# A change to a kernel

A Trainium2 kernel in Tile. Each change is traced through the code before it is run; then its result is given, and at the end why.

## The inputs

From the reference program:

~~~python
D_MODEL = 2048
BATCH = 1
SEQ = 512
DEPTH = 1
HEAD_DIM = 64
D_MIX = D_MODEL
SWA_HEADS = D_MIX // (2 * HEAD_DIM)
SWA_KV_HEADS = SWA_HEADS // 4
SB_HEADS = D_MIX // (2 * HEAD_DIM)
GQA_GROUP = SWA_HEADS // SWA_KV_HEADS
WINDOW = 128
BLOCK = 128
N_BUCKETS = 32
MAX_DISTANCE = 128
D_FF = 4 * D_MODEL
EPS = 1e-6
SWA_Q_W = SWA_HEADS * HEAD_DIM
SWA_KV_W = SWA_KV_HEADS * HEAD_DIM
SB_W = SB_HEADS * HEAD_DIM
D_IN = SWA_Q_W + 2 * SWA_KV_W + 3 * SB_W
D_CAT = SWA_Q_W + SB_W
kernel_name = "hymba_swa_sink_stickbreaking_sqrelu"
_drawn_inputs = setup_inputs
def setup_inputs(seed: int = 0) -> dict:
    key = jax.random.key(seed)
    ks = jax.random.split(key, 13)
    f32 = jnp.float32
    x = jax.random.normal(ks[0], (BATCH, SEQ, D_MODEL), f32)
    norm_attn_g = 1.0 + 0.02 * jax.random.normal(ks[1], (DEPTH, D_MODEL), f32)
    w_in = jax.random.normal(ks[2], (DEPTH, D_MODEL, D_IN), f32) * D_MODEL ** -0.5
    q_norm_g = 1.0 + 0.02 * jax.random.normal(ks[3], (DEPTH, HEAD_DIM), f32)
    k_norm_g = 1.0 + 0.02 * jax.random.normal(ks[4], (DEPTH, HEAD_DIM), f32)
    sinks = 0.5 * jax.random.normal(ks[5], (DEPTH, SWA_HEADS), f32)
    rel_bias = 0.5 * jax.random.normal(ks[6], (N_BUCKETS, SWA_HEADS), f32)
    swa_out_g = 1.0 + 0.02 * jax.random.normal(ks[7], (DEPTH, SWA_Q_W), f32)
    sb_out_g = 1.0 + 0.02 * jax.random.normal(ks[8], (DEPTH, SB_W), f32)
    w_out = jax.random.normal(ks[9], (DEPTH, D_CAT, D_MODEL), f32) * D_CAT ** -0.5
    norm_mlp_g = 1.0 + 0.02 * jax.random.normal(ks[10], (DEPTH, D_MODEL), f32)
    w_up = jax.random.normal(ks[11], (DEPTH, D_MODEL, D_FF), f32) * D_MODEL ** -0.5
    w_down = jax.random.normal(ks[12], (DEPTH, D_FF, D_MODEL), f32) * D_FF ** -0.5
    return {"x": x, "norm_attn_g": norm_attn_g, "w_in": w_in, "q_norm_g": q_norm_g,
            "k_norm_g": k_norm_g, "sinks": sinks, "rel_bias": rel_bias,
            "swa_out_g": swa_out_g, "sb_out_g": sb_out_g, "w_out": w_out,
            "norm_mlp_g": norm_mlp_g, "w_up": w_up, "w_down": w_down}
def setup_inputs(seed=0):
    import zlib
    import numpy as np
    out = dict(_drawn_inputs(seed))
    spreads = {}
    factors = {'q_norm_g': 4.68,
     'k_norm_g': 5.938,
     'sinks': 31.144,
     'swa_out_g': 76.833,
     'sb_out_g': 80.678,
     'norm_mlp_g': 14.3}
    for name, (base, spread) in spreads.items():
        noise = np.random.default_rng([zlib.crc32(name.encode()), seed]).standard_normal(out[name].shape)
        drawn = base * np.exp(spread * noise) if base else spread * noise
        out[name] = __import__('jax').numpy.asarray(drawn.astype(out[name].dtype))
    for name, factor in factors.items():
        out[name] = (out[name] * factor).astype(out[name].dtype)
    return out
~~~

## The kernel

This version passes the check below. Parts that the changes do not touch are left out, as marked.

~~~python
import math
from collections import deque
from contextlib import ExitStack
from functools import partial
import numpy as np
import concourse.bass as bass
import concourse.tile as tile
from concourse import mybir
from concourse._compat import with_exitstack
F32 = mybir.dt.float32
F32R = mybir.dt.float32r
AF = mybir.ActivationFunctionType
ALU = mybir.AluOpType
AX = mybir.AxisListType
PSUM = bass.MemoryType.PSUM
DRAM = bass.MemoryType.DRAM
P = 128
T = 512
NT = T // P
D = 2048
KD = D // P
DFF = 8192
# ... lines 23 to 27 left out
EPS = 1e-6
# ... lines 29 to 32 left out
LN_SCALE = 2.0 ** -44
# ... lines 34 to 37 left out
    large = max_exact + (np.log(ratio) / math.log(128 / max_exact) * (NB - max_exact)).astype(np.int32)
    bucket = np.where(d < max_exact, d, np.minimum(large, NB - 1))
    e = np.zeros((NB + 1, RV), np.float32)
    for i in range(RV):
        dist = 255 - i
        if 0 <= dist < P:
            e[bucket[dist], i] = 1.0
        else:
            e[NB, i] = NEG
    return e
@with_exitstack
def hymba_layer(ctx: ExitStack, tc: tile.TileContext, x, norm_attn_g, w_in, q_norm_g, k_norm_g,
                sinks, rel_bias, swa_out_g, sb_out_g, w_out, norm_mlp_g, w_up, w_down, sel, eye, out):
    nc = tc.nc
    x, out = x[0], out[0]
    w_in, w_out, w_up, w_down = w_in[0], w_out[0], w_up[0], w_down[0]
    nc.scalar.preload_act_table_set("natural_log_exp_and_others")
# ... lines 55 to 70 stand in the diff
        nc.scalar.copy(out=hi, in_=st)
        nc.vector.tensor_tensor(out=lo, in0=st, in1=hi.bitcast(F32), op=ALU.subtract)
    def wchunk(load, name, perm=None):
        st = wst.tile([P, 2, 512], F32, tag="st", name=f"st_{name}")
        load(st)
        hi = whl.tile([P, 2, 512], F32R, tag="hi", name=f"hi_{name}")
        lo = whl.tile([P, 2, 512], F32R, tag="lo", name=f"lo_{name}")
        if perm is None:
            split(st, hi, lo)
        else:
            src, dst = perm
            for kk in range(2):
                s, h, l = src(st[:, kk]), dst(hi[:, kk]), dst(lo[:, kk])
                nc.scalar.copy(out=h, in_=s)
                nc.vector.tensor_tensor(out=l, in0=s, in1=h.bitcast(F32), op=ALU.subtract)
        return hi, lo
    def cols(w, c0):
        v = w.rearrange("(k p) c -> p k c", p=P)
        return lambda c: (lambda st: nc.sync.dma_start(out=st, in_=v[:, 2 * c:2 * c + 2, c0:c0 + 512]))
    def mm3(ps, a, b, first, last):
        (ah, al), (bh, bl) = a, b
        nc.tensor.matmul(ps, ah, bh, start=first, stop=False)
        nc.tensor.matmul(ps, ah, bl, start=False, stop=False)
        nc.tensor.matmul(ps, al, bh, start=False, stop=last)
    ident = const.tile([P, P], F32, name="ident")
    nc.scalar.dma_start(out=ident, in_=eye)
    NG = 50
    gT = const.tile([P, NG], F32, name="gT")
    gin = wk.tile([16, P], F32, tag="wb", name="gin")
    nc.scalar.dma_start(out=gin, in_=norm_attn_g.rearrange("o (k p) -> (o k) p", p=P))
    xv = x.rearrange("(t p) c -> p t c", p=P)
    ss1 = const.tile([P, NT, 4], F32, name="ss1")
    hT = []
    kv_src = cols(w_in, O1)
    def xblock(n):
        xb = wtp.tile([P, NT, 512], F32, tag="wt", name=f"xb{n}")
        if n == 0:
            nc.sync.dma_start(out=xb[:, :, 0:256], in_=xv[:, :, 0:256])
            kv_parts.append(wchunk(kv_src(0), "kv0"))
            nc.sync.dma_start(out=xb[:, :, 256:512], in_=xv[:, :, 256:512])
        else:
            nc.sync.dma_start(out=xb, in_=xv[:, :, n * 512:(n + 1) * 512])
        return xb
    def xpose(n, xb):
        for kk in range(4):
            k = 4 * n + kk
# ... lines 117 to 123 stand in the diff
            hT.append(h)
    def xsquares(n, xb):
        for t in range(NT):
            junk = wk.tile([P, 512], F32, tag="wd", name=f"jx{n}_{t}")
            nc.scalar.activation(out=junk, in_=xb[:, t], func=AF.Square, accum_out=ss1[:, t, n:n + 1])
    kv_parts = []
    gps = bank("gps")
    nc.tensor.transpose(gps[:, 0:16], gin, ident[0:16, 0:16])
    nc.vector.tensor_copy(out=gT[:, 0:16], in_=gps[:, 0:16])
    xbs = [xblock(0)]
    ps_kv = [pp.tile([P, 512], F32, tag="pp", name=f"ps_kv{m}") for m in range(4)]
    def kv_products(n, parts):
        for cc, (hi, lo) in enumerate(parts):
            for m in range(4):
                ms = slice(m * P, (m + 1) * P)
                for kk in range(2):
                    k = 4 * n + 2 * cc + kk
                    mm3(ps_kv[m], (hi[:, kk, ms], lo[:, kk, ms]), (hT[k][:, 0], hT[k][:, 1]), k == 0, k == KD - 1)
    for n in range(4):
        if n:
            kv_parts = [wchunk(kv_src(2 * n), f"kv{2 * n}")]
        if n + 1 < 4:
            xbs.append(xblock(n + 1))
        kv_parts.append(wchunk(kv_src(2 * n + 1), f"kv{2 * n + 1}"))
# ... lines 148 to 151 left out
    graw = wk.tile([NG, P], F32, tag="wa", name="graw")
# ... lines 153 to 159 left out
    gps2 = bank("gps2")
    nc.tensor.transpose(gps2[:, 0:NG], graw, ident[0:NG, 0:NG])
    nc.vector.tensor_copy(out=gT[:, 16:NG], in_=gps2[:, 16:NG])
    nc.vector.tensor_scalar(out=gT[:, 48:49], in0=gT[:, 48:49], scalar1=0.125, scalar2=None, op0=ALU.mult)
    lnb = const.tile([P, 1], F32, name="lnb")
    nc.vector.memset(lnb, 0.5 * math.log(LN_SCALE))
    epsb = const.tile([P, 1], F32, name="epsb")
    nc.vector.memset(epsb, EPS * LN_SCALE)
    c15 = const.tile([P, 1], F32, name="c15")
    nc.vector.memset(c15, 1.5)
    ones2 = const.tile([P, 2], F32, name="ones2")
    nc.vector.memset(ones2, 1.0)
    bo32 = wk.tile([P, P], F32, tag="wb", name="bo32")
# ... lines 173 to 175 left out
    bo = const.tile([P, P], F32R, name="bo")
    nc.vector.tensor_copy(out=bo, in_=bo32)
    def rsqrt(ms, y, t1):
        nc.scalar.activation(out=y, in_=ms, func=AF.Ln, scale=LN_SCALE)
        nc.scalar.activation(out=y, in_=y, func=AF.Exp, scale=-0.5, bias=lnb)
        nc.scalar.square(out=t1, in_=y)
        nc.vector.tensor_tensor(out=t1, in0=ms, in1=t1, op=ALU.mult)
        nc.vector.tensor_scalar(out=t1, in0=t1, scalar1=-0.5, scalar2=1.5, op0=ALU.mult, op1=ALU.add)
        nc.vector.tensor_tensor(out=y, in0=y, in1=t1, op=ALU.mult)
    def rnorm(sums, n, r, name):
        ms = sm.tile([P, NT], F32, tag="ms", name=f"ms_{name}")
        t1 = sm.tile([P, NT], F32, tag="t1", name=f"t1_{name}")
        nc.vector.tensor_scalar(out=ms, in0=sums, scalar1=1.0 / n, scalar2=EPS, op0=ALU.mult, op1=ALU.add)
        rsqrt(ms, r, t1)
    def spread(r, dst, name):
        ps = bank(f"sp_{name}")
        for t in range(NT):
            nc.tensor.transpose(ps[:, t * P:(t + 1) * P], r[:, t:t + 1].broadcast_to([P, P]), ident)
        nc.vector.tensor_copy(out=dst, in_=ps)
    r1 = const.tile([P, NT], F32, name="r1")
# ... lines 196 to 202 stand in the diff
    nc.scalar.dma_start(out=sel_sb, in_=sel)
    rb = const.tile([NB + 1, NH], F32, name="rb")
    nc.vector.memset(rb, 1.0)
    nc.scalar.dma_start(out=rb[0:NB], in_=rel_bias)
    sink = const.tile([P, NH], F32, name="sink")
    nc.scalar.dma_start(out=sink, in_=sinks.broadcast_to([P, NH]))
    bps = bank("bps")
    nc.tensor.matmul(bps[0:NH, 0:RV], rb, sel_sb, start=True, stop=True)
    rv = wk.tile([NH, RV], F32, tag="we", name="rv")
    nc.vector.tensor_copy(out=rv, in_=bps[0:NH, 0:RV])
    skew = dram.tile([NH, P, RV], F32, name="skew")
    nc.scalar.dma_start(out=skew, in_=rv.rearrange("h (o i) -> h o i", o=1).broadcast_to([NH, P, RV]))
    def bias_ap(h):
        a = skew[h]
        return bass.AP(tensor=a.tensor, offset=a.offset + P - 1, ap=[[RV - 1, P], [1, 2 * P]])
    chains, units, flight, clock = [], deque(), deque(), [0]
    def enqueue(pair_units):
        for u in pair_units:
            units.append((clock[0] + LAG, u))
    def pump():
        clock[0] += 1
        chains[:] = [g for g in chains if next(g, None) is not None]
        if clock[0] % 2:
            begun = bool(units) and units[0][0] <= clock[0]
            if begun:
                begin, end = units.popleft()[1]
                begin()
                flight.append(end)
            flight.append(None) if not begun and flight else None
        elif len(flight) > 1:
            end = flight.popleft()
            if flight[0] is None:
                flight.clear()
            end()
# ... lines 237 to 239 left out
    def group_T(src, name, evac, perm=None, after=None):
        ps = [pp.tile([P, 512], F32, tag="pp", name=f"ps_{name}{m}") for m in range(4)]
        for c in range(KD // 2):
            hi, lo = wchunk(src(c), f"{name}{c}", perm)
            for m in range(4):
                ms = slice(m * P, (m + 1) * P)
                for kk in range(2):
                    k = 2 * c + kk
                    mm3(ps[m], (hi[:, kk, ms], lo[:, kk, ms]), (hT[k][:, 0], hT[k][:, 1]),
                        k == 0, k == KD - 1)
# ... lines 250 to 253 left out
        return [evac(m, ps[m]) for m in range(4)]
    def hilo(src, o):
        nc.scalar.copy(out=o[:, 0], in_=src)
        nc.gpsimd.tensor_tensor(out=o[:, 1], in0=src, in1=o[:, 0].bitcast(F32), op=ALU.subtract)
    def evacuated(ps, by, name):
        f = wk.tile([P, T], F32, tag="nf", bufs=4, name=f"f_{name}")
        nc.vector.scalar_tensor_tensor(out=f, in0=ps, scalar=by, in1=rbc, op0=ALU.mult, op1=ALU.mult)
        return f
    def normed(ps, gcol, name):
        qf = evacuated(ps, 1.0, name)
        o = qkp.tile([P, 2, T], F32R, tag="qk", name=f"hl_{name}")
        def chain():
            sq = wk.tile([P, T], F32, tag="wb", name=f"sq_{name}")
            nc.scalar.square(out=sq, in_=qf)
            sh = wk.tile([P, T], F32R, tag="wc", name=f"sh_{name}")
            nc.scalar.copy(out=sh, in_=sq)
            sl = wk.tile([P, T], F32R, tag="wd", name=f"sl_{name}")
            nc.vector.tensor_tensor(out=sl, in0=sq, in1=sh.bitcast(F32), op=ALU.subtract)
            for _ in range(CHAIN):
                yield True
            mp = bank(f"mp_{name}")
            nc.tensor.matmul(mp, bo, sh, start=True, stop=False)
            nc.tensor.matmul(mp, bo, sl, start=False, stop=True)
            y = wk.tile([P, T], F32, tag="wc", name=f"y_{name}")
            t1 = wk.tile([P, T], F32, tag="wd", name=f"qt_{name}")
            nc.scalar.activation(out=y, in_=mp, func=AF.Ln, scale=LN_SCALE, bias=epsb)
            nc.scalar.activation(out=y, in_=y, func=AF.Exp, scale=-0.5, bias=lnb)
            nc.scalar.square(out=t1, in_=y)
            nc.vector.scalar_tensor_tensor(out=t1, in0=mp, scalar=EPS, in1=t1, op0=ALU.add, op1=ALU.mult)
            nc.scalar.activation(out=t1, in_=t1, func=AF.Identity, scale=-0.5, bias=c15)
            nc.vector.scalar_tensor_tensor(out=qf, in0=qf, scalar=gT[:, gcol:gcol + 1], in1=y,
                                           op0=ALU.mult, op1=ALU.mult)
            nc.vector.tensor_tensor(out=qf, in0=qf, in1=t1, op=ALU.mult)
            hilo(qf, o)
        g = chain()
        next(g)
        chains.append(g)
        return o
    def scaled(ps, by, name):
        f = evacuated(ps, by, name)
        o = qkp.tile([P, 2, T], F32R, tag="qk", name=f"hl_{name}")
# ... lines 295 to 301 stand in the diff
        else:
            sq = wk.tile([P, T], F32, tag="we", name=f"osq{branch}_{c}")
            nc.scalar.square(out=sq, in_=av)
            nc.gpsimd.tensor_tensor(out=S[branch], in0=S[branch], in1=sq, op=ALU.add)
        if keep:
            return parts(av, branch, c)
        o = wk.tile([P, T], F32, tag="we", name=f"o{branch}_{c}")
        nc.scalar.copy(out=o, in_=av)
        nc.sync.dma_start(out=oscr[8 * branch + c], in_=o)
# ... lines 311 to 317 stand in the diff
        return o
    def fetch(branch, c):
        f = wk.tile([P, T], F32, tag="we", name=f"of{branch}_{c}")
        nc.sync.dma_start(out=f, in_=oscr[8 * branch + c])
        return parts(f, branch, c)
    def kv_evac(m, ps):
        if m < 2:
            return normed(ps, 49, f"k{m}")
        return evacuated(ps, 1.0, f"v{m}")
    kT0, kT1, vf0, vf1 = [kv_evac(m, ps_kv[m]) for m in range(4)]
    kT = [kT0, kT1]
    va = [vp.tile([P, KVW], F32, tag="v", name=f"va{t}") for t in range(NT)]
    def va_turn():
        yield True
        for t in range(NT):
            tr = bank(f"vt{t}")
            for m, f in enumerate((vf0, vf1)):
                nc.tensor.transpose(tr[:, m * P:(m + 1) * P], f[:, t * P:(t + 1) * P], ident)
            nc.vector.tensor_copy(out=va[t], in_=tr[:, 0:KVW])
    chains.append(va_turn())
    def swa_pair(g, m, q, turned):
# ... lines 339 to 341 left out
        bias = []
        def load_bias():
            bias.append(wk.tile([P, 2, 2 * P], F32, tag="bias", name=f"bias{c}"))
            for s in range(2):
                nc.sync.dma_start(out=bias[0][:, s], in_=bias_ap(heads[s]))
        prs_of = {}
        def scores(hf):
            sc = [bank(f"sc{c}_{hf}{s}") for s in range(2)]
            for nn in range(2):
# ... lines 351 to 353 left out
                for a, b in ((0, 0), (0, 1), (1, 0)):
                    for s in range(2):
                        rows = slice(s * DH, (s + 1) * DH)
# ... lines 357 to 360 left out
        def softmax(hf, sc):
            prs = []
            bt = bias[0]
            for s in range(2):
                h = heads[s]
                pr = wk.tile([P, 2, 256], F32, tag=("wa", "wb")[s], name=f"pr{c}_{hf}{s}")
                scv = sc[s].rearrange("p (n k) -> p n k", n=2)
                if hf == 0:
                    nc.gpsimd.memset(pr[:, 0, 0:P], NEG)
                    nc.vector.tensor_tensor(out=pr[:, 0, P:], in0=scv[:, 0, P:], in1=bt[:, s, P:], op=ALU.add)
                    nc.vector.tensor_tensor(out=pr[:, 1], in0=scv[:, 1], in1=bt[:, s], op=ALU.add)
                else:
                    nc.vector.tensor_tensor(out=pr, in0=scv,
                                            in1=bt[:, s:s + 1].broadcast_to([P, 2, 256]), op=ALU.add)
                mx = sm.tile([P, 2], F32, tag="mx", name=f"mx{c}_{hf}{s}")
                nc.vector.tensor_reduce(out=mx, in_=pr, axis=AX.X, op=ALU.max)
                nm = sm.tile([P, 2], F32, tag="nm", name=f"nm{c}_{hf}{s}")
                nc.vector.tensor_scalar(out=nm, in0=mx, scalar1=sink[:, h:h + 1], scalar2=-1.0,
                                        op0=ALU.max, op1=ALU.mult)
# ... lines 380 to 392 left out
        def turn(hf, prs):
            b0 = 1 if hf == 0 else 0
            f0 = 0 if hf == 0 else 3 * P
            for s in range(2):
                tr = bank(f"ptr{c}_{hf}{s}")
# ... lines 398 to 405 left out
        def end(hf):
# ... lines 407 to 429 left out
    def v_group(o):
        ps = [pp.tile([P, 512], F32, tag="pp", name=f"ps_v{o}{t}") for t in range(NT)]
        src = cols(w_in, O5 + 512 * o)
        for c in range(KD // 2):
            hi, lo = wchunk(src(c), f"v{o}_{c}")
            for t in range(NT):
                ts = slice(t * P, (t + 1) * P)
# ... lines 437 to 447 left out
    def sb_pair(c, q, k, vs, keep):
# ... lines 449 to 458 left out
        def weights(i, sc):
# ... lines 460 to 462 left out
            for s in range(2):
# ... lines 464 to 472 left out
                nc.vector.tensor_tensor_scan(out=a[:, ::-1], data0=ones2[:, 0:1].broadcast_to([P, w]),
                                             data1=b[:, ::-1], initial=0.0, op0=ALU.mult, op1=ALU.add)
                nc.vector.tensor_tensor(out=b, in0=z, in1=a, op=ALU.subtract)
                nc.gpsimd.affine_select(out=b[:, dg], in_=b[:, dg], pattern=[[-1, P]], compare_op=ALU.is_gt,
                                        fill=NEG, base=0, channel_multiplier=1)
                nc.scalar.activation(out=b, in_=b, func=AF.Exp)
                ws.append(b)
            return ws
        def turn(i, ws):
            w = (i + 1) * P
            for s in range(2):
                tr = bank(f"wtr{c}_{i}{s}")
                for j in range(i + 1):
                    nc.tensor.transpose(tr[:, j * P:(j + 1) * P], ws[s][:, j * P:(j + 1) * P], ident)
                nc.vector.tensor_copy(out=wt[s][:, 0:i + 1, i * P:w],
                                      in_=tr[:, 0:w].rearrange("p (j q) -> p j q", q=P))
        def begin(i):
            ws_of[i] = weights(i, scores(i))
        def end(i):
            if i == 0:
                wt.extend(wtp.tile([P, 4, 512], F32, tag="wt", name=f"wt{c}_{s}") for s in range(2))
            turn(i, ws_of.pop(i))
            if i < 3:
                return
            av = bank(f"bv{c}")
# ... lines 498 to 504 left out
            if o is not None:
                ohl[1, c] = o
        return [(partial(begin, i), partial(end, i)) for i in range(4)]
    ohl = {}
    def fetch_a(c):
        if c:
            ohl[0, c - 1] = fetch(0, c - 1)
    qkv = w_in[:, O3:O5].rearrange("(k p) (s c) -> p k s c", p=P, s=2)
    for o in range(2):
        vs = v_group(o)
        for hq in range(2):
            qd = 2 * o + hq
            def src(c, qd=qd):
                def load(st):
                    for kk in range(2):
                        nc.sync.dma_start(out=st[:, kk].rearrange("p (s c) -> p s c", s=2),
                                          in_=qkv[:, 2 * c + kk, :, qd * 256:(qd + 1) * 256])
                return load
            q0, q1, k0, k1 = group_T(src, f"qk{qd}_",
                                     lambda m, ps, qd=qd: scaled(ps, 0.125 if m < 2 else 1.0, f"b{qd}{m}"),
                                     after=fetch_a if qd == 3 else None)
            for pr, (q, k) in enumerate(((q0, k0), (q1, k1))):
                c = 2 * qd + pr
                enqueue(sb_pair(c, q, k, vs, keep=(qd == 3)))
    def branch_scale(b):
        ps = bank(f"rs{b}")
        for t in range(NT):
            nc.tensor.matmul(ps[:, 2 * t:2 * t + 2], S[b][:, t * P:(t + 1) * P], ones2, start=True, stop=True)
        r = const.tile([P, NT], F32, name=f"rb{b}")
        rnorm(ps[:, 0:2 * NT].rearrange("p (t o) -> p t o", o=2)[:, :, 0], QW, r, f"b{b}")
# ... lines 535 to 541 stand in the diff
                nc.sync.dma_start(out=st, in_=wo[:, 8 * b + 2 * c2:8 * b + 2 * c2 + 2, n * 512:(n + 1) * 512])
            hi, lo = wchunk(load, f"o{b}{n}{c2}")
            if ahead:
                ahead(c2)
            for t in range(NT):
                ts = slice(t * P, (t + 1) * P)
                for kk in range(2):
                    c = 2 * c2 + kk
                    oc = ohl[b, c]
# ... lines 551 to 556 stand in the diff
        def ahead(c2):
            for c in (2 * c2, 2 * c2 + 1):
                if (b, c) not in ohl:
                    ohl[b, c] = fetch(b, c)
        return ahead
    ra = branch_scale(0)
    def evac_a(n, t, ps):
        xs = wk.tile([P, 512], F32, tag="bias", name=f"xs{n}{t}")
        nc.sync.dma_start(out=xs, in_=xv[:, t, n * 512:(n + 1) * 512])
        nc.vector.scalar_tensor_tensor(out=xs, in0=ps, scalar=ra[:, t:t + 1], in1=xs, op0=ALU.mult, op1=ALU.add)
        nc.sync.dma_start(out=ascr[n, :, t], in_=xs)
    for n in range(4):
        out_group(0, n, evac_a, fetch_two(0) if n == 0 else fetch_two(1) if n == 3 else None)
# ... lines 570 to 655 stand in the diff
    given["eye"] = np.eye(P, dtype=np.float32)
    for name, a in given.items():
        arrays[f"in_{name}"] = a
        args.append(nc.dram_tensor(f"in_{name}", a.shape, mybir.dt.from_np(a.dtype), kind="ExternalInput").ap())
    args.append(nc.dram_tensor("out_0", (1, T, D), F32, kind="ExternalOutput").ap())
    with tile.TileContext(nc) as tc:
        hymba_layer(tc, *args)
    r = run_bass_kernel_spmd(nc, [arrays], core_ids=[0])
    return r.results[0]["out_0"]
~~~

## The check

Each version is built for the chip and then run in the instruction-level simulator with its race detector on. The run must end, and the outputs must be finite and agree with the reference within bounds. A version can fail by a data race, a semaphore race, a deadlock, NaN or inf, wrong values, a read of memory that it has not written, or a refusal by the build. The simulator fills memory that was never written with NaN and refuses most reads of bytes that still belong to an earlier tile. Tile gives a tile its slot at its first write; tiles of one tag take their slots in the order in which the code first writes them, while other ready work may be reordered; a deadlock over slots is found when the kernel is built.

## Change 1, to the kernel above

~~~diff
--- before.py
+++ after.py
@@ -55,16 +55,18 @@
     const = ctx.enter_context(tc.tile_pool(name="const", bufs=1))
     dram = ctx.enter_context(tc.tile_pool(name="dram", bufs=1, space=DRAM))
     wst = ctx.enter_context(tc.tile_pool(name="wst", bufs=4))
-    whl = ctx.enter_context(tc.tile_pool(name="whl", bufs=3))
-    big = ctx.enter_context(tc.tile_pool(name="big", bufs=KD))
+    whl = ctx.enter_context(tc.tile_pool(name="whl", bufs=4))
+    sm = ctx.enter_context(tc.tile_pool(name="sm", bufs=4))
     pp = ctx.enter_context(tc.tile_pool(name="pp", bufs=4, space=PSUM))
     pa = ctx.enter_context(tc.tile_pool(name="pa", bufs=4, space=PSUM))
-    sm = ctx.enter_context(tc.tile_pool(name="sm", bufs=4))
-    attn = ExitStack()
-    qkp = attn.enter_context(tc.tile_pool(name="qkp", bufs=7))
-    vp = attn.enter_context(tc.tile_pool(name="vp", bufs=8))
-    wtp = attn.enter_context(tc.tile_pool(name="wtp", bufs=2))
-    wk = attn.enter_context(tc.tile_pool(name="wk", bufs=2))
+    odd, even, attn = ExitStack(), ExitStack(), ExitStack()
+    big = {1: odd.enter_context(tc.tile_pool(name="big1", bufs=KD // 2)),
+           0: even.enter_context(tc.tile_pool(name="big0", bufs=KD // 2))}
+    once = attn.enter_context(tc.tile_pool(name="once", bufs=1, side="right"))
+    qkp = attn.enter_context(tc.tile_pool(name="qkp", bufs=7, side="right"))
+    vp = attn.enter_context(tc.tile_pool(name="vp", bufs=8, side="right"))
+    wtp = attn.enter_context(tc.tile_pool(name="wtp", bufs=2, side="right"))
+    wk = attn.enter_context(tc.tile_pool(name="wk", bufs=2, side="right"))
     def bank(name):
         return pa.tile([P, 512], F32, tag="pa", name=name)
     def split(st, hi, lo):
@@ -117,7 +119,7 @@
             tr = bank(f"xt{k}")
             for t in range(NT):
                 nc.tensor.transpose(tr[:, t * P:(t + 1) * P], xb[:, t, kk * P:(kk + 1) * P], ident)
-            h = big.tile([P, 2, T], F32R, tag="big", name=f"hT{k}")
+            h = big[k % 2].tile([P, 2, T], F32R, tag="big", name=f"hT{k}")
             nc.scalar.mul(out=h[:, 0], in_=tr, mul=gT[:, k:k + 1])
             nc.vector.scalar_tensor_tensor(out=h[:, 1], in0=tr, scalar=gT[:, k:k + 1],
                                            in1=h[:, 0].bitcast(F32), op0=ALU.mult, op1=ALU.subtract)
@@ -196,7 +198,7 @@
     r1s = sm.tile([P, NT], F32, tag="rs", name="r1s")
     nc.vector.tensor_reduce(out=r1s, in_=ss1, axis=AX.X, op=ALU.add)
     rnorm(r1s, D, r1, "r1")
-    rbc = const.tile([P, T], F32, name="rbc")
+    rbc = once.tile([P, T], F32, name="rbc")
     spread(r1, rbc, "r1")
     kv_products(3, kv_parts)
     sel_sb = wk.tile([NB + 1, RV], F32, tag="wc", name="sel_sb")
@@ -295,7 +297,7 @@
         hilo(f, o)
         return o
     oscr = dram.tile([2 * 8, P, T], F32, name="oscr")
-    S = [const.tile([P, T], F32, name=f"S{b}") for b in range(2)]
+    S = [once.tile([P, T], F32, name=f"S{b}") for b in range(2)]
     def finish_o(av, branch, c, keep=False):
         if c == 0:
             nc.scalar.square(out=S[branch], in_=av)
@@ -311,7 +313,7 @@
         return None
     def parts(src, branch, c):
         g = gT[:, 32 + 8 * branch + c:33 + 8 * branch + c]
-        o = big.tile([P, 2, T], F32R, tag="big", name=f"ohl{branch}_{c}")
+        o = big[branch].tile([P, 2, T], F32R, tag="big", name=f"ohl{branch}_{c}")
         nc.scalar.mul(out=o[:, 0], in_=src, mul=g)
         nc.vector.scalar_tensor_tensor(out=o[:, 1], in0=src, scalar=g, in1=o[:, 0].bitcast(F32),
                                        op0=ALU.mult, op1=ALU.subtract)
@@ -535,7 +537,7 @@
         return r
     wo = w_out.rearrange("(k p) n -> p k n", p=P)
     ascr = dram.tile([4, P, NT, 512], F32, name="ascr")
-    def out_group(b, n, evac, ahead=None):
+    def out_group(b, n, evac, ahead=None, between=None):
         ps = [pp.tile([P, 512], F32, tag="pp", name=f"ps_o{b}{n}{t}") for t in range(NT)]
         for c2 in range(4):
             def load(st, c2=c2):
@@ -551,6 +553,8 @@
                     mm3(ps[t], (oc[:, 0, ts], oc[:, 1, ts]), (hi[:, kk], lo[:, kk]), c == 0, c == 7)
                 if t % 2:
                     pump()
+            if between and c2 in (1, 2):
+                between(c2 - 1)
         for t in range(NT):
             evac(n, t, ps[t])
     def fetch_two(b):
@@ -570,86 +574,319 @@
     drain()
     rb_ = branch_scale(1)
     attn.close()
-    mp = ctx.enter_context(tc.tile_pool(name="mp", bufs=1))
-    ap = ctx.enter_context(tc.tile_pool(name="ap", bufs=8))
-    mw = ctx.enter_context(tc.tile_pool(name="mw", bufs=2))
-    x2 = [[mp.tile([P, 512], F32, name=f"x2_{n}{t}") for t in range(NT)] for n in range(4)]
-    ss2 = mp.tile([P, NT, 4], F32, name="ss2")
-    h2 = []
+    even.close()
+    HP = T // 2
+    KP = KD // 2
+    G = DFF // 256
+    x2scr = dram.tile([4, P, NT, 512], F32, name="x2scr")
+    ss2 = const.tile([P, NT, 4], F32, name="ss2")
+    rp = const.tile([P, NT], F32, name="rp")
+    hp = []
+    mlp = ExitStack()
+    tail = ExitStack()
+    for k in range(6):
+        hp.append(mlp.enter_context(tc.tile_pool(name=f"h2_{k}", bufs=1, side="right")))
+    sp = mlp.enter_context(tc.tile_pool(name="sp", bufs=2, side="right"))
+    xw = tail.enter_context(tc.tile_pool(name="xw", bufs=4, side="right"))
+    h2 = {}
+    xts = {}
     def evac_b(n, t, ps):
-        xt = x2[n][t]
+        xt = xw.tile([P, 512], F32, tag="xt", name=f"x2_{n}{t}")
         nc.sync.dma_start(out=xt, in_=ascr[n, :, t])
         nc.vector.scalar_tensor_tensor(out=xt, in0=ps, scalar=rb_[:, t:t + 1], in1=xt, op0=ALU.mult, op1=ALU.add)
-        junk = mw.tile([P, 512], F32, tag="junk", name=f"j2{n}{t}")
+        nc.sync.dma_start(out=x2scr[n, :, t], in_=xt)
+        junk = xw.tile([P, 512], F32, tag="junk", bufs=2, name=f"j2{n}{t}")
         nc.scalar.activation(out=junk, in_=xt, func=AF.Square, accum_out=ss2[:, t, n:n + 1])
+        xts[n, t] = xt
+        if n == 0:
+            if t < NT - 1:
+                return
+            ms = sm.tile([P, NT], F32, tag="ms", name="ms_rp")
+            nc.vector.tensor_scalar(out=ms, in0=ss2[:, :, 0], scalar1=1.0 / 512, scalar2=EPS,
+                                    op0=ALU.mult, op1=ALU.add)
+            nc.scalar.activation(out=rp, in_=ms, func=AF.Ln, scale=LN_SCALE)
+            nc.scalar.activation(out=rp, in_=rp, func=AF.Exp, scale=-0.5, bias=lnb)
+        for tt in range(NT) if n == 0 else (t,):
+            xs = xw.tile([P, 512], F32, tag="xs", bufs=8, name=f"xs2_{n}{tt}")
+            nc.scalar.mul(out=xs, in_=xts[n, tt], mul=rp[:, tt:tt + 1])
+            xts[n, tt] = xs
+    def turn_x2(n, kk, banks):
+        k = 2 * n + kk
+        hq = xw.tile([P, 8, HP], F32, tag="hq", bufs=2, name=f"hq{k}")
+        for r in range(2):
+            tr = banks.tile([P, 512], F32, tag="pa" if banks is pa else "pp", name=f"x2t{k}{r}")
+            c0 = (2 * kk + r) * P
+            for t in range(NT):
+                nc.tensor.transpose(tr[:, t * P:(t + 1) * P], xts[n, t][:, c0:c0 + P], ident)
+            g = gT[:, 16 + 2 * k + r:17 + 2 * k + r]
+            nc.scalar.mul(out=hq[:, 0::7] if r == 0 else hq[:, 1:3],
+                          in_=tr.rearrange("p (b t) -> p b t", b=2), mul=g)
+        for o, a, b in ((3, 7, 0), (4, 2, 3), (5, 2, 7), (6, 1, 4)):
+            nc.vector.tensor_tensor(out=hq[:, o], in0=hq[:, a], in1=hq[:, b], op=ALU.subtract)
+        hi = hp[k].tile([P, 7, HP], F32R, name=f"h2h{k}")
+        lo = hp[k].tile([P, 7, HP], F32R, name=f"h2l{k}")
+        split(hq[:, 0:7], hi, lo)
+        h2[k] = hi, lo
+    wu = w_up.rearrange("(k p) c -> p k c", p=P)
+    raws, sums, parts_u = {}, {}, {}
+    def u_load(i):
+        if i < G * KP // 2:
+            g, c = divmod(i, KP // 2)
+            st = wst.tile([P, 4, 256], F32, tag="st", name=f"st_u{i}")
+            nc.sync.dma_start(out=st, in_=wu[:, 4 * c:4 * c + 4, g * 256:(g + 1) * 256])
+            raws[i] = st.rearrange("p (a k) (r c) -> p a (k r) c", a=2, r=2)
+    def u_sums(i):
+        if i < G * KP // 2:
+            w = raws[i]
+            s_ = sp.tile([P, 2, 4, P], F32, tag="s", name=f"s_u{i}")
+            for o, a, b, op in ((s_[:, :, 0], w[:, :, 0], w[:, :, 2], ALU.add),
+                                (s_[:, :, 2], w[:, :, 1], w[:, :, 0], ALU.subtract),
+                                (s_[:, :, 1], s_[:, :, 0], w[:, :, 1], ALU.subtract),
+                                (s_[:, :, 3], w[:, :, 3], s_[:, :, 1], ALU.subtract)):
+                nc.gpsimd.tensor_tensor(out=o, in0=a, in1=b, op=op)
+            sums[i] = s_
+    def u_split(i):
+        if i < G * KP:
+            w, s_ = raws[i // 2][:, i % 2], sums[i // 2][:, i % 2]
+            hi = whl.tile([P, 7, P], F32R, tag="hi", name=f"hi_u{i}")
+            lo = whl.tile([P, 7, P], F32R, tag="lo", name=f"lo_u{i}")
+            split(w[:, 1:4], hi[:, 0:3], lo[:, 0:3])
+            split(s_, hi[:, 3:7], lo[:, 3:7])
+            parts_u[i] = hi, lo
+    U_PRODUCTS = ((0, 0, 0, 0), (2, 1, 1, 0), (1, 6, 3, 1), (3, 3, 2, 0), (5, 5, 2, 1), (4, 4, 1, 1), (6, 2, 3, 0))
+    def u_products(i, ps):
+        g, k = divmod(i, KP)
+        (wh, wl), (hh, hl) = parts_u.pop(i), h2[k]
+        begun = set()
+        for a, b, n, half in U_PRODUCTS:
+            o = ps[n][:, half * HP:(half + 1) * HP]
+            first = k == 0 and n not in begun
+            begun.add(n)
+            nc.tensor.matmul(o, wh[:, a], hh[:, b], start=first, stop=False, skip_group_check=True)
+            nc.tensor.matmul(o, wh[:, a], hl[:, b], start=False, stop=False, skip_group_check=True)
+            nc.tensor.matmul(o, wl[:, a], hh[:, b], start=False, stop=(k == KP - 1), skip_group_check=True)
+    ac = [dram.tile([7, P, 2, 4, HP], F32, name=f"ac{c}") for c in range(G // 4)]
+    def u_finish(g, ps, ew):
+        w, x_, y, z = [b.rearrange("p (h t) -> p h t", h=2) for b in ps]
+        p1 = ew.tile([P, HP], F32, tag="p1", name=f"p1_{g}")
+        e = ew.tile([P, 5, HP], F32, tag="e", name=f"e{g}")
+        u = ew.tile([P, 2, HP], F32, tag="u", name=f"u{g}")
+        nc.scalar.copy(out=p1, in_=w[:, 0])
+        nc.vector.tensor_tensor(out=e[:, 1::3], in0=p1.rearrange("p (o t) -> p o t", o=1).broadcast_to([P, 2, HP]),
+                                in1=x_, op=ALU.add)
+        yield
+        nc.vector.tensor_tensor(out=u, in0=e[:, 4:5].broadcast_to([P, 2, HP]), in1=y, op=ALU.add)
+        yield
+        nc.vector.tensor_tensor(out=e[:, 0:4:2], in0=u, in1=z, op=ALU.add)
+        nc.vector.tensor_tensor(out=e[:, 3], in0=u[:, 1], in1=y[:, 0], op=ALU.add)
+        a = ew.tile([P, 8, HP], F32, tag="a", name=f"a{g}")
+        nc.scalar.activation(out=a[:, 0:4], in_=e[:, 0:4], func=AF.Relu)
+        yield
+        nc.scalar.square(out=a[:, 0:4], in_=a[:, 0:4])
+        yield
+        nc.vector.tensor_tensor(out=a[:, 4], in0=a[:, 0], in1=a[:, 3], op=ALU.add)
+        nc.vector.tensor_tensor(out=a[:, 5], in0=a[:, 4], in1=a[:, 1], op=ALU.subtract)
+        yield
+        nc.vector.tensor_tensor(out=a[:, 6], in0=a[:, 1], in1=a[:, 0], op=ALU.subtract)
+        nc.vector.tensor_tensor(out=a[:, 7], in0=a[:, 2], in1=a[:, 5], op=ALU.subtract)
+        ah = ew.tile([P, 7, HP], F32R, tag="ah", name=f"ah{g}")
+        al = ew.tile([P, 7, HP], F32R, tag="al", name=f"al{g}")
+        nc.scalar.copy(out=ah, in_=a[:, 1:8])
+        yield
+        nc.vector.tensor_tensor(out=al, in0=a[:, 1:8], in1=ah.bitcast(F32), op=ALU.subtract)
+        yield
+        for half, part in enumerate((ah, al)):
+            nc.sync.dma_start(out=ac[g // 4][:, :, half, g % 4].rearrange("i p t -> p i t"), in_=part.bitcast(F32))
+        yield
+    def u_step(i, ps, finishing):
+        if i % 2 == 0:
+            u_load(i // 2 + 4)
+            u_sums(i // 2 + 2)
+        u_split(i + 2)
+        u_products(i, ps)
+        if finishing is not None:
+            next(finishing, None)
+    def u_begin(c2):
+        if c2 == 3:
+            for i in range(4):
+                u_load(i)
+            u_sums(0)
+            u_split(0)
+            u_sums(1)
     for n in range(4):
-        out_group(1, n, evac_b)
-        for kk in range(4):
-            k = 4 * n + kk
-            tr = bank(f"x2t{k}")
-            for t in range(NT):
-                nc.tensor.transpose(tr[:, t * P:(t + 1) * P], x2[n][t][:, kk * P:(kk + 1) * P], ident)
-            h = big.tile([P, 2, T], F32R, tag="big", name=f"h2{k}")
-            g = gT[:, 16 + k:17 + k]
-            nc.scalar.mul(out=h[:, 0], in_=tr, mul=g)
-            nc.vector.scalar_tensor_tensor(out=h[:, 1], in0=tr, scalar=g, in1=h[:, 0].bitcast(F32),
-                                           op0=ALU.mult, op1=ALU.subtract)
-            h2.append(h)
-    r2 = mp.tile([P, 16], F32, name="r2")[:, 0:NT]
-    r2s = sm.tile([P, NT], F32, tag="rs", name="r2s")
-    nc.vector.tensor_reduce(out=r2s, in_=ss2, axis=AX.X, op=ALU.add)
-    rnorm(r2s, D, r2, "r2")
-    r2bc = mp.tile([P, T], F32, name="r2bc")
-    spread(r2, r2bc, "r2")
-    def up(f):
-        ps = [pp.tile([P, 512], F32, tag="pp", name=f"ps_u{f}{m}") for m in range(4)]
-        src = cols(w_up, 512 * f)
-        for c in range(KD // 2):
-            hi, lo = wchunk(src(c), f"u{f}_{c}")
-            for m in range(4):
-                ms = slice(m * P, (m + 1) * P)
-                for kk in range(2):
-                    k = 2 * c + kk
-                    mm3(ps[m], (hi[:, kk, ms], lo[:, kk, ms]), (h2[k][:, 0], h2[k][:, 1]), k == 0, k == KD - 1)
-        acts = []
-        for m in range(4):
-            u = mw.tile([P, T], F32, tag="u", name=f"u{f}{m}")
-            nc.vector.scalar_tensor_tensor(out=u, in0=ps[m], scalar=0.0, in1=r2bc, op0=ALU.max, op1=ALU.mult)
-            nc.scalar.square(out=u, in_=u)
-            a = ap.tile([P, 2, T], F32R, tag="a", name=f"a{f}{m}")
-            split(u, a[:, 0], a[:, 1])
-            acts.append(a)
-        return acts
-    wd = w_down.rearrange("(k p) n -> p k n", p=P)
-    def down(f, acts):
-        for n in range(4):
-            ps = [bank(f"ps_d{f}{n}{t}") for t in range(NT)]
-            for c in range(2):
-                hi, lo = wchunk(lambda st: nc.sync.dma_start(
-                    out=st, in_=wd[:, 4 * f + 2 * c:4 * f + 2 * c + 2, n * 512:(n + 1) * 512]), f"d{f}{n}{c}")
-                for t in range(NT):
-                    ts = slice(t * P, (t + 1) * P)
+        out_group(1, n, evac_b, ahead=u_begin if n == 3 else None,
+                  between=None if n == 0 else lambda kk, n=n: turn_x2(n - 1, kk, pa))
+    u_split(1)
+    odd.close()
+    left = ExitStack()
+    hp.extend(left.enter_context(tc.tile_pool(name=f"h2_{k}", bufs=1)) for k in (6, 7))
+    def u_banks(g):
+        pool, tag = ((pa, "pa"), (pp, "pp"))[g % 2]
+        return [pool.tile([P, 512], F32, tag=tag, name=f"ps_u{g}{m}") for m in range(4)]
+    ps = u_banks(0)
+    for i in range(KP):
+        if i in (3, 4):
+            turn_x2(3, i - 3, pp)
+        u_step(i, ps, None)
+    q2 = const.tile([P, NT], F32, name="q2")
+    ms2 = sm.tile([P, NT], F32, tag="ms", name="ms_2")
+    nc.vector.tensor_reduce(out=q2, in_=ss2, axis=AX.X, op=ALU.add)
+    nc.vector.tensor_scalar(out=ms2, in0=q2, scalar1=1.0 / D, scalar2=EPS, op0=ALU.mult, op1=ALU.add)
+    for _ in range(2):
+        nc.vector.tensor_tensor(out=ms2, in0=ms2, in1=rp, op=ALU.mult)
+    nc.vector.reciprocal(out=q2, in_=ms2)
+    tail.close()
+    ew = left.enter_context(tc.tile_pool(name="ew", bufs=1))
+    for g in range(1, G):
+        finishing = u_finish(g - 1, ps, ew)
+        ps = u_banks(g)
+        for i in range(g * KP, (g + 1) * KP):
+            u_step(i, ps, finishing)
+    finishing = u_finish(G - 1, ps, ew)
+    mlp.close()
+    NC = G // 4
+    rw = ctx.enter_context(tc.tile_pool(name="rw", bufs=6, side="right", reuse_waits="tile"))
+    t3 = ctx.enter_context(tc.tile_pool(name="t3", bufs=2, side="right", reuse_waits="tile"))
+    ab = ctx.enter_context(tc.tile_pool(name="ab", bufs=7, side="right", reuse_waits="tile"))
+    wd = w_down.rearrange("(g r p) n -> r p g n", r=2, p=P)
+    raw, tsum, act, parts_d = {}, {}, {}, {}
+    D_PRODUCTS = (("P1", 0, "B11", 0, False), ("P5", 3, "T1", 2, False), ("P7", 5, "T3", 3, False),
+                  ("P6", 4, "T2", 1, False), ("P2", 1, "B21", 0, True), ("P3", 6, "B22", 2, True),
+                  ("P4", 2, "T4", 3, True))
+    def d_load(cj, r):
+        if cj < 2 * NC:
+            c, j = divmod(cj, 2)
+            for h in range(2):
+                st = rw.tile([P, 2, 1024], F32, tag="rw", name=f"st_d{cj}{r}{h}")
+                nc.sync.dma_start(out=st, in_=wd[1 - r, :, 4 * c + 2 * h:4 * c + 2 * h + 2,
+                                                 j * 1024:(j + 1) * 1024])
+                for n in range(2):
+                    raw[cj, f"B{r + 1}{n + 1}", h] = st[:, :, n * 512:(n + 1) * 512]
+    def d_act(c, i):
+        if c < NC:
+            a = ab.tile([P, 2, 4, HP], F32R, tag="a", name=f"ad{c}{i}")
+            nc.sync.dma_start(out=a.bitcast(F32), in_=ac[c][i])
+            act[c, i] = a
+    def d_sum(cj, name):
+        if cj < 2 * NC:
+            a, b = {"T1": ("B12", "B11"), "T2": ("B22", "T1"), "T3": ("B22", "B12"), "T4": ("B21", "T2")}[name]
+            for h in range(2):
+                pool, tag = (t3, "t3") if name == "T3" else (wst, "st")
+                o = pool.tile([P, 2, 512], F32, tag=tag, name=f"{name}_{cj}{h}")
+                nc.gpsimd.tensor_tensor(out=o, in0=raw[cj, a, h], in1=raw[cj, b, h], op=ALU.subtract)
+                raw[cj, name, h] = o
+    def d_split(q):
+        if q < 14 * NC:
+            cj, s = divmod(q, 7)
+            for h in range(2):
+                hi = whl.tile([P, 2, 512], F32R, tag="hi", name=f"hi_d{q}{h}")
+                lo = whl.tile([P, 2, 512], F32R, tag="lo", name=f"lo_d{q}{h}")
+                split(raw[cj, D_PRODUCTS[s][2], h], hi, lo)
+                parts_d[q, h] = hi, lo
+    def d_take(q, banks):
+        cj, s = divmod(q, 7)
+        c, j = divmod(cj, 2)
+        name, _, _, b, _ = D_PRODUCTS[s]
+        last = c == NC - 1
+        def column(n, tt, i):
+            return 2 * j + n, 2 * i + tt
+        def done(o, n, t):
+            nc.sync.dma_start(out=out[t * P:(t + 1) * P, n * 512:(n + 1) * 512], in_=o)
+        def onto(o, n, t):
+            xt = x2p.tile([P, 512], F32, tag="x2", name=f"x2r{n}{t}")
+            nc.sync.dma_start(out=xt, in_=x2scr[n, :, t])
+            nc.vector.scalar_tensor_tensor(out=o, in0=o, scalar=q2[:, t:t + 1], in1=xt, op0=ALU.mult, op1=ALU.add)
+        target = {"P1": "U2", "P6": "U2", "P5": "C22", "P7": "C22", "P2": "C11", "P3": "C12", "P4": "C21"}[name]
+        n_, i_ = {"U2": (0, 0), "C22": (1, 1), "C11": (0, 0), "C12": (1, 0), "C21": (0, 1)}[target]
+        for tt in range(2):
+            o, ps = sums_d[target, j, tt], banks[b][tt]
+            n, t = column(n_, tt, i_)
+            if c == 0 and name not in ("P7", "P6"):
+                nc.scalar.copy(out=o, in_=ps)
+            elif last and name in ("P2", "P3", "P4"):
+                nc.vector.scalar_tensor_tensor(out=o, in0=ps, scalar=q2[:, t:t + 1], in1=o,
+                                               op0=ALU.mult, op1=ALU.add)
+                done(o, n, t)
+            else:
+                nc.vector.tensor_tensor(out=o, in0=o, in1=ps, op=ALU.add)
+        if not last:
+            return
+        for tt in range(2):
+            if name == "P1":
+                n, t = column(0, tt, 0)
+                onto(sums_d["C11", j, tt], n, t)
+            if name == "P6":
+                for target, n_, i_ in (("C22", 1, 1), ("C12", 1, 0), ("C21", 0, 1)):
+                    o = sums_d[target, j, tt]
+                    n, t = column(n_, tt, i_)
+                    nc.gpsimd.tensor_tensor(out=o, in0=o, in1=sums_d["U2", j, tt], op=ALU.add)
+                    onto(o, n, t)
+                    if target == "C22":
+                        done(o, n, t)
+    ORDER = [p[1] for p in D_PRODUCTS]
+    before = None
+    for cj in range(2 * NC):
+        c, j = divmod(cj, 2)
+        if cj == 0:
+            d_load(0, 0)
+            d_act(0, ORDER[0])
+            d_sum(0, "T1")
+            d_split(0)
+            d_load(0, 1)
+            for i in ORDER[1:]:
+                d_act(0, i)
+        banks = {}
+        for s, (name, ai, _, b, more) in enumerate(D_PRODUCTS):
+            q = 7 * cj + s
+            if s == 0:
+                d_load(cj + 1, 0)
+                d_sum(cj, "T3")
+            elif s == 1:
+                d_sum(cj, "T2")
+            elif s == 2:
+                d_load(cj + 1, 1)
+            elif s == 3:
+                d_sum(cj, "T4")
+            elif s == 5:
+                d_sum(cj + 1, "T1")
+            if j == 1 and s:
+                d_act(c + 1, ORDER[s - 1])
+            elif j == 0 and c and s == 0:
+                d_act(c, ORDER[6])
+            d_split(q + 1)
+            if before is not None:
+                d_take(*before)
+            if not more:
+                pool, tag = ((pa, "pa"), (pp, "pp"))[b // 2]
+                banks[b] = [pool.tile([P, 512], F32, tag=tag, name=f"ps_d{q}{tt}") for tt in range(2)]
+            a = act[c, ai]
+            for h in range(2):
+                bh, bl = parts_d.pop((q, h))
+                for tt in range(2):
+                    ts = slice(tt * P, (tt + 1) * P)
                     for kk in range(2):
-                        a = acts[2 * c + kk]
-                        mm3(ps[t], (a[:, 0, ts], a[:, 1, ts]), (hi[:, kk], lo[:, kk]),
-                            c == 0 and kk == 0, c == 1 and kk == 1)
-            for t in range(NT):
-                nc.vector.tensor_tensor(out=x2[n][t], in0=ps[t], in1=x2[n][t], op=ALU.add)
-                if f == DFF // 512 - 1:
-                    nc.sync.dma_start(out=out[t * P:(t + 1) * P, n * 512:(n + 1) * 512], in_=x2[n][t])
-    prev = None
-    for f in range(DFF // 512):
-        acts = up(f)
-        if prev is not None:
-            down(f - 1, prev)
-        prev = acts
-    down(DFF // 512 - 1, prev)
+                        al, ar = a[:, 0, 2 * h + kk, ts], a[:, 1, 2 * h + kk, ts]
+                        o = banks[b][tt]
+                        first, end = h == 0 and kk == 0 and not more, h == 1 and kk == 1
+                        nc.tensor.matmul(o, al, bh[:, kk], start=first, stop=False, skip_group_check=True)
+                        nc.tensor.matmul(o, al, bl[:, kk], start=False, stop=False, skip_group_check=True)
+                        nc.tensor.matmul(o, ar, bh[:, kk], start=False, stop=end, skip_group_check=True)
+            before = q, banks
+            if q == 0:
+                for _ in finishing:
+                    pass
+                left.close()
+                acc = ctx.enter_context(tc.tile_pool(name="acc", bufs=1, reuse_waits="tile"))
+                x2p = ctx.enter_context(tc.tile_pool(name="x2p", bufs=4, reuse_waits="tile"))
+                sums_d = {(n, j, tt): acc.tile([P, 512], F32, name=f"{n}_{j}{tt}")
+                          for n in ("U2", "C22", "C11", "C12", "C21") for j in range(2) for tt in range(2)}
+    d_take(*before)
 _INS = ['x', 'norm_attn_g', 'w_in', 'q_norm_g', 'k_norm_g', 'sinks', 'rel_bias', 'swa_out_g', 'sb_out_g',
         'w_out', 'norm_mlp_g', 'w_up', 'w_down']
 def kernel(**inputs):
     import concourse.bacc as bacc
     from concourse.bass_utils import run_bass_kernel_spmd
-    nc = bacc.Bacc("TRN2", target_bir_lowering=False, num_devices=1)
+    nc = bacc.Bacc("TRN2", target_bir_lowering=False, num_devices=1, dynamic_dma_scratch_size=1024)
     arrays, args = {}, []
     given = {n: np.ascontiguousarray(inputs[n]) for n in _INS}
     given["sel"] = bias_select()
~~~

### Trace

1. Hunks in order.
 - Pools: `whl` goes 3 to 4. `big` splits into `big[1]` (odd) and `big[0]` (even), 8 slots each. The attention pools move to `side="right"`.
 - `hT{k}` goes to `big[k % 2]`. `rbc` and `S` go to `once`. `parts` uses `big[branch]`.
 - `out_group` gains `between`.
 - The MLP becomes a 2x2 seven-product scheme for up and down. New SBUF pools are `h2_*`, `sp`, `xw`, `ew`, `rw`, `t3`, `ab`, `acc`, `x2p`. New DRAM tiles are `x2scr` and `ac`. PSUM pools `pa` and `pp` are reused.
 - DMA scratch becomes 1024.

2. Split of `big`. In the last `group_T`, `fetch_a(c)` writes `ohl[0, c-1]` into the slot of the even tile `hT[2c-2]`. Chunk c-1 is that tile's last reader, since `k = 2 * c + kk`. The call at c therefore needs only products already written. The call's exact place is in omitted lines, but chunk c-1 precedes it in any loop position. Branch 1 has eight tiles for eight slots. `even.close()` follows all of `out_group(0, ...)`, and `odd.close()` follows `out_group(1, ...)`. `rbc` and `S` are last read before `attn.close()`, by `branch_scale(1)` at the latest.

3. Does space hold? Backing is 229376 bytes; with 1024 scratch, 228352.
 - Out-projection phase: six `h2` pools 6·2·7168 = 86016, `sp` 8192, `xw` 8192+4096+16384+16384 = 45056, `wst` 16384, `whl` 32768, `big1` 32768. Sum 221184, leaving 7168.
 - Before `left.close()`: `rw` 49152, `t3` 8192, `ab` 57344, `wst`+`whl` 49152, `h2_6/7` 28672, `ew` 1024+5120+2048+8192+7168+7168 = 30720. Sum 226272.

4. Recheck of that last sum: 49152+8192+57344 = 114688; +49152 = 163840; +28672 = 192512; +30720 = 223232. The 226272 is wrong; 223232 stands, leaving 5120 for `const` and `sm`. Printed `const` tiles: `ident` 512, `bo` 512, `gT` 200, `ss1` and `ss2` 64 each, `rb` and `sink` 64 each, plus small columns, near 1800. `sm` has [P,4] and [P,2] tiles, 4 slots a tag, near 1 KiB for a handful of tags. About 2.8 KiB fits. After that, `acc` 40960 + `x2p` 8192 replace 59392.

5. Deferred norm. `rp` comes from columns 0 to 511 only, so `xs` is x2·rp, not the true norm. Is that compensated? Relu then square carries rp². `ms2` is the full mean square times `rp` twice, and `q2 = 1/ms2`, so q2·rp² = 1/ms. Any approximation in `rp` cancels.

6. Up algebra. `w` index is 2k+r: w0=(k0,c0), w1=(k0,c1), w2=(k1,c0), w3=(k1,c1). Sums: s0=w0+w2, s1=s0−w1, s2=w1−w0, s3=w3−s1. With output rows swapped (A11=w1, A12=w3, A21=w0, A22=w2) these are S1, S2, S3, S4. `hq`: 0=B11, 7=B12 (`0::7` of eight gives 0 and 7), 1=B21, 2=B22, 3=B12−B11, 4=B22−T1, 5=B22−B12, 6=B21−T2. `U_PRODUCTS` pairs w1·B11, w3·B21, w2·T4, s0·T1, s2·T3, s1·T2, s3·B22: P1, P2, P4, P5, P7, P6, P3. `u_finish`: e1=P1+P2, e4=P1+P6, u=(U2+P5, U2+P7), e0=u0+P3, e2=u1+P4, e3=u1+P5. All four are right.

7. PSUM bits: two 256-column halves share a bank, and only the first product into it has `start`. For bank 2, (3,3,2,0) starts and (5,5,2,1) does not. The Trainium skill's PSUM page says a start clears the bits of the whole 2 KiB bank on its quadrants, and an unstarted matmul overwrites where the bit is clear. Half 1 is thus overwritten on k=0, then added. Bank 0's half 1 is never written; `u_finish` reads only `w[:, 0]`.

8. Down algebra. a0=C12, a1=C11, a2=C21, a3=C22 of the swapped result; `wd[1 - r]` swaps the contraction blocks to match. a4=a0+a3=S1, a5=S2, a6=a1−a0=S3, a7=S4. The stored slice `1:8` gives A11, A12, A22, S1, S2, S3, S4, matching indices 0,1,2,3,4,5,6 in `D_PRODUCTS`. Banks: P2 onto P1; P3 onto P5; P4 onto P7; P6 alone. With U2=P1+P6, C12=U2+P5+P3 and C21=U2+P7+P4.

9. `d_take` runs one product late: P1 is taken at s=1, and P2 is added to its bank at s=4. Last c: P1 finalises U2's share and puts C11 on x2; P6 adds U2 to C22, C12, C21 and scales; P3 and P4 add `ps·q2`. `acc` tiles begin with a copy at c=0 (P1, P5, P2, P3, P4), so no unwritten read. They are created at q=0; the first take is at q=1.

10. Slot rings.
 - `rw` (6): `d_load(cj+1,1)` at s=2 takes cj's B1x slots, last read by T3 at s=0; `d_load(cj+2,0)` takes B2x, last split at s=4.
 - `wst`: T4 takes T1 (read by T2 at s=1, split at s=0); the next T1 at s=5 takes T2 (split s=2, read s=3); the next T2 takes T4 (split s=5).
 - `ab` (7): `d_act(c+1, ORDER[s-1])` follows the product s−1 of j=1; the seventh is at the next s=0.
 - `whl` (4): q and q+1 need two each.
 - u phase: `u_load(j+4)` at i=2j reuses raws[j], split at steps 2j−2 and 2j−1; `sp` likewise.

11. Generator: eight yields, eight `u_step` calls per group, and the eighth call issues the DMAs. The final one is exhausted at q=0, before `left.close()` and before `d_act(7, ...)` is traced. Its banks are `pp` (g=31); P1 uses `pa`, and P5 asks for `pp` only at s=1. No slot wait points backward. `turn_x2(3, ...)` at i=3,4 fills h2[6], h2[7] before products 6 and 7; its `pp` banks are free after evacuation.

12. Operands. GpSimd touches SBUF only (`u_sums`, `d_sum`, U2 adds). Each Vector instruction has at most one PSUM tensor. The DMA through `ac` uses `bitcast(F32)` on both sides, so the sync queue does no cast and bits of rounded F32R values return unchanged. Would the build object that a matmul's F32R operand was filled by a DMA typed F32? The Trainium skill does not say; no printed line refuses it. `x2scr` is written in `evac_b` for every n,t before `onto` reads it.

13. Weighing: algebra, accumulation bits and rings close. The riskiest access is the F32R activations loaded by `nc.sync.dma_start(out=a.bitcast(F32), in_=ac[c][i])`, closed by `part.bitcast(F32)` storing already rounded values; the space margin of about 2 KiB is second. The expectation is a pass; a build refusal is the main alternative.

Verdict before the run: it passes the check (chance of passing: 80 in 100).

### Result

The version passed the check. It also gave the right result on a Trainium2 chip.

## Why change 1 passed

A near version deadlocked:

~~~text
DeadlockException: Deadlock detected!
Tile s_u2_7018 (needed by I-7019, InstTensorTensor from kernel.py::646) is waiting for a slot of tag 's' of pool 'sp' (bufs=2); all of that tag's slots are held by s_u0_6876, s_u1_6932.
Tile st_o133_6926 (needed by I-6927, InstDMACopy from kernel.py::544) is waiting for a slot of tag 'st' of pool 'wst' (bufs=4); all of that tag's slots are held by st_u0_6868, st_u1_6870, st_u2_6872, st_u3_6874.
If the tiles on a line above must be live at the same time, raise bufs= for their tag or give some of them another tag.
  line 899, in kernel: with tile.TileContext(nc) as tc:
~~~

From that version to this one:

~~~diff
--- before.py
+++ after.py
@@ -708,11 +708,10 @@
             next(finishing, None)
     def u_begin(c2):
-        if c2 == 2:
+        if c2 == 3:
             for i in range(4):
                 u_load(i)
             u_sums(0)
-        if c2 == 3:
+            u_split(0)
             u_sums(1)
-            u_split(0)
     for n in range(4):
         out_group(1, n, evac_b, ahead=u_begin if n == 3 else None,
~~~

The place most easily broken is the handover of `wst` from the last out-projection chunk to the up-projection. Four slots carry tag `st`, and the four `u_load` calls fill all of them. In this version `u_begin` acts at `if c2 == 3:`, and `out_group` calls `ahead(c2)` after `wchunk(load, f"o{b}{n}{c2}")`, so `st_o133` has its slot before `st_u0` asks for one.

The near version loaded at `c2 == 2`. The message shows `st_o133` waiting while `st_u0` to `st_u3` hold every slot. `st_u0` is released only after `u_sums(0)`, `u_split(0)` and `u_split(1)`. Both splits stand later in the code than `wchunk` for `o133`, and share tags `hi` and `lo` with it. The stated rule is that tiles of one tag are first written in code order, so `hi_u0` follows `hi_o133`, which needs `st_o133`: a cycle. That link through `hi` is inferred; the message names only the `st` and `sp` holders. `s_u2` waits for the slot of `s_u0`, which `u_split(0)` and `u_split(1)` read last; `s_u1` is held for `u_split(2)` and `u_split(3)`, which come later still.

Here the four loads, `u_sums(0)` and `u_split(0)` all stand after the `wchunk` of chunk 3, and `u_split(1)` comes before `u_load(4)` and `u_sums(2)`.

The trace in hindsight. The forecast was right, but its ring check missed the closest risk. Step 10 checks the steady `u_load(j+4)` ring, and its numbers hold; no step follows `u_begin`, where the near version deadlocked. Step 11's "No slot wait points backward" is true here, yet the `st` handover that decides it was not traced.

Step 3's "Sum 226272" is false: the listed parts give 223232, as step 4 itself corrects. The other sums recount correctly. Steps 2 and 4 rest partly on left-out lines and on estimated small tiles.

The run settles the doubt of step 12 about the DMA typed F32 feeding F32R operands, and the space margin: the build accepted both.

To carry over. When loads for a next phase are issued ahead through a pool still used by the current phase, list first writes per tag in code order at the handover, and check that the old phase's last tile gets its slot before the early loads fill the ring or that their releasing readers do not stand behind it.
